# A change to a kernel

A Trainium2 kernel in Tile. Each change is traced through the code before it is run; then its result is given, and at the end why.

## The inputs

From the reference program:

~~~python
D_MODEL = 1024
BATCH = 1
SEQ = 256
DEPTH = 2
DEC_BATCH = 1
DEC_SEQ = 256
PAST_LEN = 128
MLA_HEADS = 8
MLA_Q_LORA = 384
MLA_KV_LORA = 256
MLA_NOPE = 64
MLA_ROPE = 32
MLA_V = 64
MLA_QK = MLA_NOPE + MLA_ROPE
ROPE_THETA = 10000.0
Q_BLOCK = 128
RG_WIDTH = 512
RG_BLOCKS = 8
RG_BW = RG_WIDTH // RG_BLOCKS
RG_CONV = 4
RG_C = 8.0
GDN_HEADS = 4
GDN_DK = 128
GDN_DV = 128
GDN_CONV = 4
GDN_CHUNK = 64
N_BRANCH = 3
BRANCH_WIDTH = 512
D_FF = 2816
FFN_CONV = 3
EPS = 1e-6
IN_SPLITS = (MLA_Q_LORA, MLA_KV_LORA + MLA_ROPE, RG_WIDTH, RG_WIDTH,
             GDN_HEADS * (2 * GDN_DK + GDN_DV), GDN_HEADS * GDN_DV,
             2 * GDN_HEADS, 2 * GDN_HEADS, N_BRANCH * D_MODEL)
N_IN = sum(IN_SPLITS)
kernel_name = 'hybrid_mla_rglru_gdn_encoder'
~~~

The reference program's inputs, by name, type and shape:

~~~text
x_prompt: float32 [1, 256, 1024]
x_sample: float32 [1, 256, 1024]
c_prompt: float32 [1, 1024]
c_sample: float32 [1, 1024]
ln1_g: float32 [2, 1024]
w_mod: float32 [2, 1024, 6144]
b_mod: float32 [2, 6144]
w_in: float32 [2, 1024, 6832]
mla_q_norm_g: float32 [2, 384]
mla_w_uq: float32 [2, 384, 768]
mla_kv_norm_g: float32 [2, 256]
mla_w_ukv: float32 [2, 256, 1024]
rg_conv_w: float32 [2, 4, 512]
rg_conv_b: float32 [2, 512]
rg_w_a: float32 [2, 2, 8, 64, 64]
rg_b_a: float32 [2, 2, 512]
rg_w_i: float32 [2, 2, 8, 64, 64]
rg_b_i: float32 [2, 2, 512]
rg_lam: float32 [2, 2, 512]
gdn_conv_w: float32 [2, 4, 1536]
gdn_a_log: float32 [2, 2, 4]
gdn_dt_bias: float32 [2, 2, 4]
gdn_norm_g: float32 [2, 128]
w_branch: float32 [2, 3, 512, 1024]
w_out: float32 [2, 1024, 1024]
ln2_g: float32 [2, 1024]
ffn_w_up: float32 [2, 1024, 5632]
ffn_conv_w: float32 [2, 3, 5632]
ffn_conv_b: float32 [2, 5632]
ffn_w_down: float32 [2, 2816, 1024]
final_norm_g: float32 [1024]
~~~

## The kernel

This version passes the check below. Parts that the changes do not touch are left out, as marked.

~~~python
from contextlib import ExitStack
import numpy as np
import concourse.bass as bass
import concourse.tile as tile
from concourse import mybir
F32 = mybir.dt.float32
F32R = mybir.dt.float32r
BF16 = mybir.dt.bfloat16
AF = mybir.ActivationFunctionType
ALU = mybir.AluOpType
AX = mybir.AxisListType
PSUM = bass.MemoryType.PSUM
DRAM = bass.MemoryType.DRAM
P = 128
T = 512
S = 256
DM = 1024
DEPTH = 2
NFF = 22
# ... lines 20 to 26 stand in the diff
    o += [("uq", j) for j in range(6)] + [("uk", j) for j in range(4)] + [("pad",), ("uv",)]
    o += [("gate", 0, d) for d in range(8)] + [("br", 0, d) for d in range(8)]
    o += [("close",)]
    o += gdn(1)
    o += [("x", 0), ("x", 1), ("g", 0), ("b", 0), ("x", 2), ("g", 1), ("b", 1), ("x", 3), ("g", 2)]
    o += gdn(2)
    o += [("b", 2), ("g", 3), ("b", 3)]
    for d in range(8):
        o += [("gate", 1, d), ("br", 1, d)]
        if d == 3:
            o += gdn(3)
    o += [("z", h) for h in range(4)]
    o += [("gate", 2, d) for d in range(8)] + [("br", 2, d) for d in range(8)]
    o += [("close2",), ("out3",)] + [("out", d) for d in range(3, 8)]
# ... lines 41 to 47 stand in the diff
NU = sum(SIZE[j[0]] for j in JOBS)
NCH = -(-NU // UC)
PV = {}
_n = 0
for _name, _w in [("ln1_g", 8), ("ln2_g", 8), ("b_mod", 48), ("q_norm_g", 3), ("kv_norm_g", 2),
                  ("rg_conv_w", 16), ("rg_conv_b", 4), ("rg_b_a", 8), ("rg_b_i", 8), ("rg_lam", 8),
                  ("gdn_conv_w", 48), ("gdn_norm_g", 1), ("ffn_conv_w", 132), ("ffn_conv_b", 44),
                  ("a_log", 8), ("dt_bias", 8)]:
    PV[_name] = (_n, _w)
    _n += _w
NPV = _n
CC = {}
_n = 0
for _name, _w in [("ident", 128), ("ones", 128), ("incf", 128), ("incb", 128), ("strf", 128),
# ... lines 62 to 65 left out
def constants():
    c = np.zeros((P, NCC), np.float32)
    def put(name, a):
        o, w = CC[name]
        c[:, o:o + w] = a
    m = np.arange(P)[:, None]
    i = np.arange(P)[None, :]
    put("ident", m == i)
    put("ones", 1.0)
    put("incf", m <= i)
    put("incb", m >= i)
    put("strf", m > i)
    put("strb", m < i)
# ... lines 79 to 85 left out
    put("sel", sel)
    inv = (1.0 / (np.float32(10000.0) ** (np.arange(0, 32, 2, dtype=np.float32) / np.float32(32)))).astype(np.float32)
    ang = (np.arange(S, dtype=np.float32)[None, :] * inv[:, None]).astype(np.float32)
    cos, sin = np.cos(ang), np.sin(ang)
    scale = np.float32(96.0 ** -0.5)
    rope = np.zeros((P, 3, S), np.float32)
    rope[:, 0] = np.tile(cos, (8, 1)) * scale
# ... lines 93 to 105 left out
class Event:
    def __init__(self, drv):
        self.drv, self.t = drv, None
    def set(self, delay=0.0):
        self.t = self.drv.now + delay
class Driver:
    def __init__(self):
        self.now = 0.0
        self.tasks = []
        self.spare = []
    def event(self):
        return Event(self)
    def spawn(self, gen):
        self.tasks.append([self.now, gen])
        self.poll()
# ... lines 121 to 133 left out
    def until(self, ev):
        while not self._ready(ev):
            before = self.now, len(self.tasks)
            ran = False
            for task in list(self.tasks):
                if task in self.tasks and self._ready(task[0]):
                    self._step(task, self.tasks)
                    ran = True
            if ran:
                continue
            if self.spare:
                task = self.spare[0]
                self._step(task, self.spare)
                continue
            wakes = [w[0].t if isinstance(w[0], Event) else w[0] for w in self.tasks] + [ev.t]
            wakes = [w for w in wakes if w is not None and w > self.now]
            assert wakes, "nothing to wait for"
            self.now = min(wakes)
    def drain_spare(self):
        while self.spare:
            self._step(self.spare[0], self.spare)
    def finish(self):
        while self.tasks:
            ev = self.event()
# ... lines 158 to 161 left out
class Tensor:
    def __init__(self, pe, drv):
        self.pe, self.drv = pe, drv
    def matmul(self, out, lhsT, rhs, **kw):
        n = rhs.free_size()
        if lhsT.dtype == F32:
            m = lhsT.free_size()
            t = max(4 * 0.42 * n, 1.06 * m) * (m / 128.0 if m < 128 else 1.0)
        else:
            t = max(0.42 * n, 107.0)
        self.drv.now += t * 1e-3
        return self.pe.matmul(out, lhsT, rhs, **kw)
    def transpose(self, out, in_, ident):
        self.drv.now += 0.11
        return self.pe.transpose(out, in_, ident)
def body(tc, xT, cT, wall, wmod, pvec, fng, cst, neg, rope, xinit, yT, dbg=None):
# ... lines 178 to 182 left out
def _body(es, tc, nc, xT, cT, wall, wmod, pvec, fng, cst, neg, rope, xinit, yT, dbg):
    V, A, G = nc.vector, nc.scalar, nc.gpsimd
    drv = Driver()
    PE = Tensor(nc.tensor, drv)
    depth = pvec.shape[1]
    cp = es.enter_context(tc.tile_pool(name="const", bufs=1))
    xp = es.enter_context(tc.tile_pool(name="xm", bufs=8))
    hp = es.enter_context(tc.tile_pool(name="h", bufs=1))
    wp = es.enter_context(tc.tile_pool(name="w", bufs=2))
    sp = es.enter_context(tc.tile_pool(name="small", bufs=1))
    mm = es.enter_context(tc.tile_pool(name="mm", bufs=3, space=PSUM))
    aux = es.enter_context(tc.tile_pool(name="aux", bufs=5, space=PSUM))
# ... lines 195 to 200 left out
    pv = cp.tile([P, depth, NPV], F32, name="pv")
    nc.scalar.dma_start(pv, pvec)
    fg = cp.tile([P, 8], F32, name="fg")
    nc.scalar.dma_start(fg, fng)
    csil = cp.tile([P, 8, 32], F32, name="csil")
    ident, ones = C("ident"), C("ones")
# ... lines 207 to 215 left out
    epsc = {EPS: column(EPS, "eps1"), 4 * EPS: column(4 * EPS, "eps4")}
    tiny = column(1e-30, "tiny")
    dx = [dp.tile([8, P, 32], F32, name=f"dx{i}", tag=f"dx{i}", bufs=1) for i in range(2)]
    def debug(name, ap):
        if dbg is None or name not in dbg:
            return
        o = nc.dram_tensor("dbg_" + name, tuple(ap.shape), F32, kind="ExternalOutput").ap()
        nc.sync.dma_start(o, ap)
    def mul(out, a, b, eng=None):
        (eng or V).tensor_tensor(out, a, b, ALU.mult)
    def add(out, a, b, eng=None):
        (eng or V).tensor_tensor(out, a, b, ALU.add)
    def sub(out, a, b, eng=None):
        (eng or V).tensor_tensor(out, a, b, ALU.subtract)
    def stt(out, a, s, b, op0, op1):
        V.scalar_tensor_tensor(out, a, s, b, op0, op1)
    def f32(ap):
        return ap.bitcast(F32)
    def split(x, hi, lo, pool=False):
        if pool:
            G.tensor_scalar(hi, x, 1.0, 0.0, ALU.mult, ALU.add)
        else:
            A.copy(hi, x)
        sub(lo, x, f32(hi))
    def aux_tile(shape=(P, T), name="aux"):
        return aux.tile(list(shape), F32, name=name, tag="aux")
    def bc(ap, n):
# ... lines 243 to 267 stand in the diff
            sub(wl, raw, f32(wh))
            state["piece"] = (wh, wl)
        wh, wl = state["piece"]
        o = (u % UC) * P
        state["u"] = u + 1
        return wh[:, o:o + P], wl[:, o:o + P]
    def bank():
        return mm.tile([P, T], F32, name="mm_" + state["job"], tag="mm")
    def mm3(ps, w, x, first, last):
        PE.matmul(ps, w[0], x[0], start=first, stop=False)
        PE.matmul(ps, w[0], x[1], start=False, stop=False)
        PE.matmul(ps, w[1], x[0], start=False, stop=last)
    def gemm(xs):
        ps = bank()
        for k, x in enumerate(xs):
# ... lines 283 to 336 stand in the diff
    def softplus(out, x, n):
        e = sp.tile([P, 32], F32, name="spe", tag="spe")[:, 0:n]
        z = sp.tile([P, 32], F32, name="spz", tag="spz")[:, 0:n]
        q = sp.tile([P, 32], F32, name="spq", tag="spq")[:, 0:n]
        V.tensor_scalar(e, x, -1.0, None, ALU.mult)
        V.tensor_tensor(e, e, x, ALU.min)
        A.activation(e, e, AF.Exp)
        V.tensor_scalar(z, e, 2.0, None, ALU.add)
        V.reciprocal(z, z)
        mul(z, z, e)
        mul(e, z, z)
        V.tensor_scalar(q, e, 1.0 / 19, 1.0 / 17, ALU.mult, ALU.add)
        for d in (15, 13, 11, 9, 7, 5, 3, 1):
            mul(q, q, e)
            V.tensor_scalar(q, q, 1.0 / d, None, ALU.add)
        stt(q, q, 2.0, z, ALU.mult, ALU.mult)
        stt(out, x, 0.0, q, ALU.max, ALU.add)
    def setup(l):
        def pcol(name):
            o, w = PV[name]
            return pv[:, l, o:o + w]
        d = {}
        t = sp.tile([P, 8], F32, name="p_sp", tag="p_sp", bufs=2)
        nl = sp.tile([P, 8], F32, name="p_nl", tag="p_nl", bufs=2)
# ... lines 361 to 364 left out
        t = sp.tile([P, 16], F32, name="p_hb", tag="p_hb", bufs=2)
        o, _ = PV["rg_b_a"]
        V.tensor_scalar(t, pv[:, l, o:o + 16], 0.5, None, ALU.mult)
        d["hb"] = t
        t = sp.tile([P, 1], F32, name="p_ng", tag="p_ng", bufs=2)
        V.tensor_scalar(t, pcol("gdn_norm_g"), 0.5, None, ALU.mult)
        d["ng"] = t
        t = sp.tile([P, 8], F32, name="p_ea", tag="p_ea", bufs=2)
        A.activation(t, pcol("a_log"), AF.Exp)
# ... lines 374 to 376 left out
    def conv(dst, ps, w, bias, lo):
        if bias is None:
            A.activation(dst, ps, AF.Copy, scale=w[lo])
        else:
            A.activation(dst, ps, AF.Identity, bias=bias, scale=w[lo])
        d3, p3 = halves(dst), halves(ps)
        for k in range(len(w)):
            s = k - lo
            if s < 0:
# ... lines 386 to 401 stand in the diff
            out.append((hh, hl))
            debug(f"h{which}_{k}_{l}", t)
        return out
    def square_sum(x, acc, k, pool, tag, bufs):
        if k == 0:
            A.activation(acc, x, AF.Square)
        else:
# ... lines 409 to 414 stand in the diff
        drv.until(ev)
    def run(gen):
        for _ in gen:
            pass
    xs = []
    with tc.tile_pool(name="start", bufs=1) as stp:
        negs = stp.tile([P, 2, P], F32, name="negs")
        nc.scalar.dma_start(negs, neg)
        for d in range(2):
            V.tensor_copy(negm[d], negs[:, d, :])
        zero = stp.tile([P, 8, 32], F32, name="zero")
        G.memset(zero, 0.0)
# ... lines 427 to 454 stand in the diff
        def pcol(name, i=None):
            o, w = PV[name]
            return pv[:, l, o:o + w] if i is None else pv[:, l, o + i:o + i + 1]
        stack = ExitStack()
# ... lines 459 to 465 stand in the diff
        ev_cq, ev_ckv, ev_q, ev_mla = (drv.event() for _ in range(4))
        lr = {"raws": [], "acc": None}
        Kt = mp.tile([96, 8, T], F32, name="Kt", tag="Kt")
        Qt = mp.tile([96, 8, T], F32, name="Qt", tag="Qt")
        Vt = mp.tile([P, 4, T], F32, name="Vt", tag="Vt")
        rt_ = mp.tile([P, 3, S], F32, name="rope", tag="rope")
        nc.scalar.dma_start(rt_, rope)
        def rep2(ap):
            return ap.unsqueeze(1).to_broadcast([ap.shape[0], 2, S])
        def key_rope(misc):
            rk = rt_[:, 2, :]
            kr1 = mp.tile([32, T], F32, name="kr1", tag="m2", bufs=M2)
            kr2 = mp.tile([32, T], F32, name="kr2", tag="m2", bufs=M2)
            mul(halves(kr1), halves(misc[0:32]), rep2(rk[0:32]))
            mul(halves(kr2), halves(misc[32:64]), rep2(rk[32:64]))
            add(Kt[64:96, 0, :], kr1, kr2)
            for hd in range(1, 8):
                G.tensor_scalar(Kt[64:96, hd, :], Kt[64:96, 0, :], 1.0, 0.0, ALU.mult, ALU.add)
        def low_rank_in(ps, i, n, gname, out, ev):
            if i == 0:
                lr["raws"] = []
                lr["acc"] = mp.tile([P, T], F32, name="lracc", tag="m2", bufs=M2)
            t = mp.tile([P, T], F32, name="lr", tag="m2", bufs=M2)
            A.copy(t, ps)
            square_sum(t, lr["acc"], i, mp, "m2", M2)
            lr["raws"].append(t)
            if i == n - 1:
                drv.spawn(low_rank(lr["raws"], lr["acc"], n, gname, out, ev))
        def low_rank(raws, acc, n, gname, out, ev):
            yield 3.0
            r = rstd(acc, n * P, EPS)
            for i in range(n):
                stt(raws[i], raws[i], pcol(gname, i), r, ALU.mult, ALU.mult)
# ... lines 499 to 501 left out
                out.append((ch, cl))
            ev.set(8.0 + 1.8 * n)
        def query(j):
            if j == 0:
                drv.until(ev_cq)
            ps = gemm(cq)
            if j < 4:
                A.activation(Qt[0:64, 2 * j, :], ps[0:64], AF.Copy, scale=96.0 ** -0.5)
                A.activation(Qt[0:64, 2 * j + 1, :], ps[64:128], AF.Copy, scale=96.0 ** -0.5)
                return
            cosq, sinq = rep2(rt_[:, 0, :]), rep2(rt_[:, 1, :])
            a = mp.tile([P, T], F32, name="ra", tag="m2", bufs=M2)
            b = mp.tile([P, T], F32, name="rb", tag="m2", bufs=M2)
            mul(halves(a), halves(ps), cosq)
            mul(halves(b), halves(ps), sinq)
            lr["rope", j] = (a, b)
            if j == 5:
                (a, at), (b, bt) = lr["rope", 4], lr["rope", 5]
# ... lines 520 to 527 stand in the diff
            for k in range(2):
                first = unit()
                assert (state["u"] - 1) % 4 == 0
                o = ((state["u"] - 1) % UC) * P
                ws.append((state["piece"][0][:, o:o + T], state["piece"][1][:, o:o + T]))
                for _ in range(3):
                    unit()
            for t in range(4):
                ps = bank()
                sl = slice(t * P, (t + 1) * P)
                for k in range(2):
                    wh, wl = ws[k]
                    ch, cl = ckv[k]
                    PE.matmul(ps, ch[:, sl], wh, start=(k == 0), stop=False)
                    PE.matmul(ps, ch[:, sl], wl, start=False, stop=False)
                    PE.matmul(ps, cl[:, sl], wh, start=False, stop=(k == 1))
                    drv.poll()
                A.copy(Vt[:, t, :], ps)
        def attend(pairs):
            yield ev_q
            for j in pairs:
# ... lines 549 to 551 left out
                for g in range(2):
                    po = aux_tile((P, S), "att_o")
                    for e in range(2):
                        hd = 2 * j + e
                        ps = aux_tile((P, 2, S), "att_s")
                        for qb in range(2):
                            PE.matmul(ps[:, qb, :], Qt[:, hd, g * S + qb * P:g * S + (qb + 1) * P],
                                      Kt[:, hd, g * S:(g + 1) * S], start=True, stop=True)
                        st = mp.tile([P, 8], F32, name="st", tag="st", bufs=4)
                        V.tensor_reduce(st[:, 0:2], ps, AX.X, ALU.max, negate=True)
                        pt = mp.tile([P, 2, S], F32, name="pt", tag="m2", bufs=M2)
                        for qb in range(2):
                            A.activation(pt[:, qb, :], ps[:, qb, :], AF.Exp, bias=st[:, qb:qb + 1],
# ... lines 565 to 568 left out
                        yield 4.5
                        px = aux_tile((P, 2, S), "att_t")
# ... lines 571 to 576 left out
                        for kb in range(2):
                            PE.matmul(po[64 * e:64 * e + 64, :], Vt[:, 2 * g + kb, hd * 64:hd * 64 + 64],
                                      pT[:, kb, :], start=(kb == 0), stop=(kb == 1),
                                      tile_position=(0, 64 * e))
# ... lines 581 to 586 left out
        def rg_in(i):
            o, _ = PV["rg_conv_w"]
# ... lines 589 to 598 left out
        def rg_gate(i):
# ... lines 600 to 602 left out
            sq = ap.tile([P, T], F32, name="gsq", tag="rt", bufs=RT)
# ... lines 604 to 609 left out
        def rg_scan(i):
# ... lines 611 to 613 left out
            for d in range(2):
# ... lines 615 to 625 left out
                A.activation(a, s, AF.Exp, scale=-1.0)
                A.activation(s, s, AF.Tanh)
                A.activation(m, a, AF.Square)
                stt(m, m, 1.0, s, ALU.add, ALU.mult)
                f = 0 if d == 0 else S - 1
                V.memset(m[:, f::S], 1.0)
                V.memset(a[:, f::S], 0.0)
                A.activation(m, m, AF.Sqrt, bias=tiny, scale=0.0625)
                mul(u, u, m)
                if d == 0:
                    V.tensor_tensor_scan(s, a, u, 0.0, ALU.mult, ALU.add)
                else:
                    V.tensor_tensor_scan(s[:, ::-1], a[:, ::-1], u[:, ::-1], 0.0, ALU.mult, ALU.add)
                hs.append(s)
            add(hs[0], hs[0], hs[1])
            mul(xc, hs[0], gls[i])
            debug(f"org{i}_{l}", xc)
            split(xc, xh, xl, pool=True)
            o_rg.append((xh, xl))
            rev["all"] = drv.event()
            rev["all"].set(20.0)
        tg = {}
        def gate(b, d):
            ps = gemm(h)
# ... lines 650 to 654 left out
            A.activation(t, ps, AF.Tanh, scale=0.5)
            tg[b, d] = t
        def branch(b, d):
            if d == 0:
                drv.until((ev_mla, rev.get("all"), gdn.ev_o)[b])
            ps = gemm((o_mla, o_rg, gdn.o)[b])
            t = tg[b, d]
            stt(t, t, 1.0, ps, ALU.add, ALU.mult)
            if b:
                add(mixed[d], mixed[d], t)
            debug(f"mix{b}_{d}_{l}", mixed[d])
        def out_row(ps, d):
            xr = op_.tile([P, T], F32, name="xr", tag="xr", bufs=2)
            nc.scalar.dma_start(xr, xdram[:, d, :])
            t = xp.tile([P, T], F32, name="x", tag="x")
# ... lines 670 to 676 stand in the diff
        def up(ps, n):
            ow, _ = PV["ffn_conv_w"]
            j, e = n // 2, n % 2
            i = e * NFF + j
            t = fp.tile([P, T], F32, name="cv", tag="t", bufs=FT)
            conv(t, ps, [pv[:, l, ow + 44 * k + i:ow + 44 * k + i + 1] for k in range(3)],
                 pcol("ffn_conv_b", i), 1)
            uv.append(t)
            if e == 0:
                return
            sg = fp.tile([P, T], F32, name="sg", tag="t", bufs=FT)
            A.activation(sg, uv[1], AF.Tanh, scale=0.5)
            stt(sg, sg, 1.0, uv[1], ALU.add, ALU.mult)
            mul(sg, sg, uv[0])
            ah = fp.tile([P, T], F32R, name="ah", tag="ah", bufs=NFF)
            al = fp.tile([P, T], F32R, name="al", tag="al", bufs=NFF)
            split(sg, ah, al)
            acts.append((ah, al))
            uv.clear()
        last = l + 1 == depth
# ... lines 697 to 714 stand in the diff
                drv.spawn(gdn.part(k[1], ix[0], gemm(h)))
            elif k == "uq":
                query(ix[0])
            elif k == "uk":
                j = ix[0]
                if j == 0:
                    drv.until(ev_ckv)
                ps = gemm(ckv)
                A.copy(Kt[0:64, 2 * j, :], ps[0:64])
                V.tensor_copy(Kt[0:64, 2 * j + 1, :], ps[64:128])
            elif k == "pad":
                unit(), unit()
            elif k == "uv":
# ... lines 728 to 730 left out
                drv.spawn(attend((0, 1)))
                drv.spawn(attend((2, 3)))
            elif k == "gate":
                gate(*ix)
            elif k == "br":
                branch(*ix)
            elif k == "close":
                for t in range(8):
                    debug(f"K{t}_{l}", Kt[:, t, :])
                    debug(f"Q{t}_{l}", Qt[:, t, :])
                mstack.close()
                RT = 9
                ap = stack.enter_context(tc.tile_pool(name="rg", bufs=1))
                gdn.g2 = stack.enter_context(tc.tile_pool(name="g2", bufs=1))
                for hd in range(4):
                    drv.spawn(gdn.solve(hd))
            elif k == "x":
                rg_in(*ix)
            elif k == "g":
                rg_gate(*ix)
            elif k == "b":
                rg_scan(*ix)
            elif k == "z":
                hd = ix[0]
                ps = gemm(h)
                zt = ap.tile([P, T], F32, name="zt", tag="rt", bufs=RT)
                A.activation(zt, ps, AF.Tanh, scale=0.5)
                stt(zt, zt, 1.0, ps, ALU.add, ALU.mult)
                oh = ap.tile([P, T], F32R, name="goh", tag="xch", bufs=4)
                ol = ap.tile([P, T], F32R, name="gol", tag="xcl", bufs=4)
                gdn.gated(hd, zt, oh, ol)
            elif k == "close2":
                stack.close()
                ostack = ExitStack()
                op_ = ostack.enter_context(tc.tile_pool(name="outp", bufs=1))
                ms_ = []
                for d in range(8):
                    mh = op_.tile([P, T], F32R, name="mh", tag="mh", bufs=8)
                    ml = op_.tile([P, T], F32R, name="ml", tag="ml", bufs=8)
# ... lines 770 to 824 stand in the diff
                nc.sync.dma_start(yT[:, d, :], y)
        fstack.close()
class GDN:
    def __init__(self, nc, tc, env):
        self.__dict__.update(env)
        self.nc, self.tc = nc, tc
        self.heads = {}
        self.o = []
        self.ev_g, self.ev_o = self.drv.event(), self.drv.event()
        self.ev_k = [self.drv.event() for _ in range(4)]
        self.ev_on = [self.drv.event() for _ in range(4)]
        self.ev_free = [self.drv.event() for _ in range(4)]
        self.ev_a = [self.drv.event() for _ in range(4)]
        self.cw = [[self.pv[:, self.l, PV["gdn_conv_w"][0] + 12 * k + i:PV["gdn_conv_w"][0] + 12 * k + i + 1]
                    for k in range(4)] for i in range(12)]
    def gates(self, ab):
        V, A, G, PE = self.V, self.A, self.G, self.PE
        g1, C = self.g1, self.C
        yield 1.5
        ps = self.aux_tile((P, 4, 80), "gates")
# ... lines 845 to 851 left out
        V.tensor_tensor(al, ps[:, :, 64:72], dtb, ALU.add)
        A.activation(self.beta, ps[:, :, 72:80], AF.Tanh, scale=0.5)
        V.tensor_scalar(self.beta, self.beta, 0.5, 0.5, ALU.mult, ALU.add)
# ... lines 855 to 857 left out
        yield 9.0
        pc = self.aux_tile((P, 4, 16), "gates")
        for k, (m, d) in enumerate((("incf", 0), ("incb", 1), ("strf", 0), ("strb", 1))):
# ... lines 861 to 866 left out
        A.activation(ex, pc, AF.Exp)
# ... lines 868 to 878 left out
    def part(self, what, h, ps):
        V, A, G, PE = self.V, self.A, self.G, self.PE
# ... lines 881 to 885 left out
        hd = self.heads[h]
# ... lines 887 to 889 left out
        A.activation(s, c, AF.Tanh, scale=0.5)
# ... lines 891 to 901 left out
        slot = "kq".index(what)
# ... lines 903 to 919 left out
    def solve(self, h):
# ... lines 921 to 925 left out
        nc, V, A, G, PE = self.nc, self.V, self.A, self.G, self.PE
        g2, C = self.g2, self.C
        hd = self.heads[h]
# ... lines 929 to 962 left out
        at = E
        for u in range(2):
            pg = self.aux_tile((P, 2, 2, P), "gdn_gram")
            for v in range(2):
                sl = slice((2 * u + v) * P, (2 * u + v + 1) * P)
# ... lines 968 to 1016 left out
        for d in range(2):
            for t in range(4):
                for q in qs:
                    PE.matmul(pw[q, d, t, :], B[d][q, t, q], W[q, 0, d, t, :], start=True, stop=True,
                              tile_position=(q.start, q.start))
# ... lines 1022 to 1026 left out
        for d in range(2):
            for t in range(4):
                for q in qs:
                    PE.matmul(pw[q, 0, d, t, :], W[q, 1, d, t, :], vs[q, d, t, :], start=True, stop=True,
                              tile_position=(q.start, q.start))
                    PE.matmul(pw[q, 1, d, t, :], vs[q, d, t, :], W[q, 1, d, t, :], start=True, stop=True,
                              tile_position=(q.start, q.start))
# ... lines 1034 to 1037 left out
        for t in range(4):
            for p in range(2):
                a, b = qs[2 * p], qs[2 * p + 1]
                PE.matmul(pv_[b, t, :], B[0][a, t, b], W[a, 0, 0, t, :], start=True, stop=True,
                          tile_position=(a.start, b.start))
                PE.matmul(pv_[a, t, :], B[1][b, t, a], W[b, 0, 1, t, :], start=True, stop=True,
                          tile_position=(b.start, a.start))
# ... lines 1045 to 1053 left out
        py = self.aux_tile((P, 4, 32), "gdn_l32")
        for t in range(4):
            for p in range(2):
                a, b = qs[2 * p], qs[2 * p + 1]
                c = a if p else b
                PE.matmul(px[c, t, :], W[c, 1, p, t, :], vs[c, t, :], start=True, stop=True,
                          tile_position=(c.start, c.start))
                PE.matmul(py[a, t, :], vs[b, t, :], W[b, 1, 0, t, :], start=True, stop=True,
                          tile_position=(b.start, a.start))
                PE.matmul(py[b, t, :], vs[a, t, :], W[a, 1, 1, t, :], start=True, stop=True,
                          tile_position=(a.start, b.start))
# ... lines 1065 to 1079 left out
        py = self.aux_tile((P, 4, 64), "gdn_l64")
# ... lines 1081 to 1118 left out
        PE.matmul(po, self.zb, self.zb.unsqueeze(1).to_broadcast([P, 4, P]), start=True, stop=False,
                  skip_group_check=True)
# ... lines 1121 to 1128 left out
        on = g2.tile([P, T], F32, name="on", tag="on", bufs=4)
        pof = po.rearrange("p t n -> p (t n)")
        sq = g2.tile([P, T], F32, name="osq", tag="r", bufs=2)
# ... lines 1132 to 1138 left out
    def gated(self, h, zt, oh, ol):
        def task():
# ... lines 1141 to 1143 left out
            self.debug(f"ogdn{h}_{self.l}", on)
            self.split(on, oh, ol)
            self.o.append((oh, ol))
            if len(self.o) == 4:
                self.ev_o.set(9.0)
        self.drv.spawn(task())
# ... lines 1150 to 1152 left out
def pack(inp):
    f = {k: np.asarray(v) for k, v in inp.items()}
    depth = f["w_in"].shape[0]
    x = np.concatenate([f["x_prompt"][0], f["x_sample"][0]], 0)
    xT = x.T.reshape(8, P, T).transpose(1, 0, 2)
    c = np.concatenate([f["c_prompt"], f["c_sample"]], 0)
    cT = np.zeros((P, 8, 32), np.float32)
    cT[:, :, 0:2] = c.T.reshape(8, P, 2).transpose(1, 0, 2)
    wall = np.zeros((depth, NCH * UC, P, P), np.float32)
    pvec = np.zeros((P, depth, NPV), np.float32)
    wmod = np.zeros((depth, 12, 4, P, 2, T), np.float32)
    for l in range(depth):
        wi = f["w_in"][l]
        misc = np.zeros((DM, P), np.float32)
        misc[:, 0:32] = wi[:, 640:672]
        misc[:, 32:48] = wi[:, 656:672]
        misc[:, 48:64] = wi[:, 640:656]
        misc[:, 64:80] = wi[:, 3744:3760]
        seg = {"mla": _units(np.concatenate([misc, wi[:, 0:640]], 1)), "gdn": _units(wi[:, 1696:3232]),
               "x": _units(wi[:, 672:1184]), "g": _units(wi[:, 1184:1696]), "z": _units(wi[:, 3232:3744]),
               "gate": _units(wi[:, 3760:]), "out": _units(f["w_out"][l]), "down": _units(f["ffn_w_down"][l])}
        uq = f["mla_w_uq"][l].reshape(384, 8, 96)
        seg["uq"] = _units(np.concatenate([uq[:, :, 0:64].reshape(384, 512), uq[:, :, 64:80].reshape(384, P),
                                           uq[:, :, 80:96].reshape(384, P)], 1))
        ukv = f["mla_w_ukv"][l].reshape(256, 8, 128)
        seg["uk"] = _units(ukv[:, :, 0:64].reshape(256, 512))
        uv = ukv[:, :, 64:128].reshape(2, P, 4, P).transpose(0, 2, 1, 3).reshape(8, P, P)
        br = [_units(f["w_branch"][l, b]) for b in range(3)]
        up = _units(f["ffn_w_up"][l]).reshape(2, NFF, 8, P, P).transpose(1, 0, 2, 3, 4).reshape(2 * NFF, 8, P, P)
        blk = np.zeros((4, 2, 2, P, P), np.float32)
        for e, nm in enumerate(("rg_w_a", "rg_w_i")):
            w = f[nm][l].reshape(2, 4, 2, 64, 64)
            for s in range(2):
                blk[:, :, e, 64 * s:64 * s + 64, 64 * s:64 * s + 64] = w[:, :, s].transpose(1, 0, 2, 3)
        def side(w):
# ... lines 1188 to 1199 stand in the diff
                w = seg["gate"][8 * ix[0] + ix[1]]
            elif k == "br":
                w = br[ix[0]][ix[1]]
            elif k == "b":
                w = blk[ix[0]]
            elif k == "uv":
                w = uv
            elif k == "out3":
                w = side(seg["out"])
            elif k == "up3":
                w = side(up)
            elif k == "up":
                w = up[ix[0]]
            elif SIZE[k] and k != "pad":
                w = seg[k][ix[0]]
            n = SIZE[k]
            if n and k != "pad":
                wall[l, u:u + n] = w.reshape(n, P, P)
            u += n
        wmod[l] = f["w_mod"][l].reshape(4, 2, P, 12, T).transpose(3, 0, 2, 1, 4)
        def put(name, a):
            o, w = PV[name]
            pvec[:, l, o:o + w] = a
        ch = lambda v: np.asarray(v).reshape(-1, P).T
        put("ln1_g", ch(f["ln1_g"][l]))
        put("ln2_g", ch(f["ln2_g"][l]))
        put("b_mod", ch(f["b_mod"][l]))
        put("q_norm_g", ch(f["mla_q_norm_g"][l]))
        put("kv_norm_g", ch(f["mla_kv_norm_g"][l]))
        for nm in ("rg_conv_w", "rg_conv_b", "rg_b_a", "rg_b_i", "rg_lam", "gdn_conv_w", "gdn_norm_g",
                   "ffn_conv_w", "ffn_conv_b"):
            put(nm, ch(f[nm][l]))
        put("a_log", np.broadcast_to(f["gdn_a_log"][l].reshape(1, 8), (P, 8)))
        put("dt_bias", np.broadcast_to(f["gdn_dt_bias"][l].reshape(1, 8), (P, 8)))
    wall = wall.reshape(depth, NCH, UC, P, P).transpose(0, 1, 3, 2, 4).reshape(depth, NCH, P, UC * P)
    wmod = wmod.reshape(depth, 12, 4, P, 2 * T)
    fng = f["final_norm_g"].reshape(8, P).T
    return dict(xT=xT, cT=cT, wall=wall, wmod=wmod, pvec=pvec, fng=fng, **constants())
def kernel(**inputs):
# ... lines 1239 to 1242 left out
    for name, a in pack(inputs).items():
        a = np.ascontiguousarray(a)
        arrays[f"in_{name}_dram"] = a
        args.append(nc.dram_tensor(f"in_{name}_dram", a.shape, mybir.dt.from_np(a.dtype), kind="ExternalInput").ap())
    args.append(nc.dram_tensor("out_0_dram", (P, 8, T), F32, kind="ExternalOutput").ap())
# ... lines 1248 to 1252 left out
~~~

## The check

Each version is built for the chip and then run in the instruction-level simulator with its race detector on. The run must end, and the outputs must be finite and agree with the reference within bounds. A version can fail by a data race, a semaphore race, a deadlock, NaN or inf, wrong values, a read of memory that it has not written, or a refusal by the build. The simulator fills memory that was never written with NaN and refuses most reads of bytes that still belong to an earlier tile. Tile gives a tile its slot at its first write; tiles of one tag take their slots in the order in which the code first writes them, while other ready work may be reordered; a deadlock over slots is found when the kernel is built. The race detector takes semaphore waits and drains, with what follows from them, as order. Queue order serves between TensorE's matmuls and transposes, except in the row-tile case below; on another engine it does not order a compute instruction's write after an earlier compute instruction's read, whatever the distance. It also counts as data races, when nothing orders them, two engines on one PSUM bank and 32-partition quadrant, reads included; two matmuls from different row tiles of one tiling mode into one bank and quadrant; and two Pool instructions in which different Q7 cores both read or both write the same 16 partitions, the cores being counted from each operand's start partition. A wait on an engine's compute instruction covers its earlier compute instructions. Most reads of SBUF or PSUM bytes last written under another tensor's name are refused, padding included.

## Change 1, to the kernel above

~~~diff
--- before.py
+++ after.py
@@ -20,7 +20,7 @@
 EPS = 1e-6
 UC = 8
 def jobs():
-    o = [("in3",), ("q", 2), ("kv", 0), ("kv", 1)]
+    o = [("in6",)]
     def gdn(h):
         return [("gq", h), ("gk", h), ("gv", h)]
     o += gdn(0)
@@ -41,7 +41,7 @@
     o += [("up3",)] + [("up", j) for j in range(3, 2 * NFF)]
     o += [("down", d) for d in range(8)]
     return o
-SIZE = {"in3": 24, "q": 8, "kv": 8, "gq": 8, "gk": 8, "gv": 8, "uq": 3, "uk": 2, "pad": 2, "uv": 8,
+SIZE = {"in6": 48, "gq": 8, "gk": 8, "gv": 8, "uq": 3, "uk": 2, "pad": 2, "uv": 8,
         "gate": 8, "br": 4, "x": 8, "g": 8, "b": 4, "z": 8, "out3": 24, "out": 8, "up3": 24, "up": 8,
         "down": NFF, "close": 0, "close2": 0}
 JOBS = jobs()
@@ -243,25 +243,37 @@
         return ap.unsqueeze(len(ap.shape)).to_broadcast(list(ap.shape) + [n])
     def halves(ap):
         return ap.rearrange("p (g s) -> p g s", g=2)
+    def rstd_of(ps, n, eps, mulb=1.0, parts=1):
+        r = sp.tile([P, T], F32, name="rstd", tag="rn", bufs=2)
+        t = sp.tile([P, T], F32, name="rstdt", tag="rn", bufs=2)
+        w = T // parts
+        sl = [slice(i * w, i * w + w) for i in range(parts)]
+        for c in sl:
+            A.activation(r[:, c], ps[:, c], AF.Ln, bias=epsc[eps], scale=1.0 / n)
+        for c in sl:
+            A.activation(r[:, c], r[:, c], AF.Exp, scale=-0.5)
+            stt(t[:, c], ps[:, c], n * eps, r[:, c], ALU.add, ALU.mult)
+            stt(t[:, c], t[:, c], -0.5 * mulb / n, r[:, c], ALU.mult, ALU.mult)
+            stt(r[:, c], t[:, c], 1.5 * mulb, r[:, c], ALU.add, ALU.mult)
+        return r
     def rstd(sq, n, eps, mulb=1.0):
         ps = aux_tile(name="ssq")
         PE.matmul(ps, ones, sq, start=True, stop=True)
-        r = sp.tile([P, T], F32, name="rstd", tag="rn", bufs=2)
-        t = sp.tile([P, T], F32, name="rstdt", tag="rn", bufs=2)
-        A.activation(r, ps, AF.Ln, bias=epsc[eps], scale=1.0 / n)
-        A.activation(r, r, AF.Exp, scale=-0.5)
-        stt(t, ps, n * eps, r, ALU.add, ALU.mult)
-        mul(t, t, r)
-        V.tensor_scalar(t, t, -0.5 * mulb / n, 1.5 * mulb, ALU.mult, ALU.add)
-        mul(r, r, t)
-        return r
+        return rstd_of(ps, n, eps, mulb)
     NRAW = 3
     state = {"l": 0, "u": 0, "piece": None, "job": ""}
+    ahead = {}
+    def prefetch(c, l=None):
+        l = state["l"] if l is None else l
+        if (l, c) not in ahead:
+            raw = wp.tile([P, UC * P], F32, name="raw", tag="raw", bufs=NRAW)
+            nc.sync.dma_start(raw, wall[l, c])
+            ahead[l, c] = raw
     def unit():
         u = state["u"]
         if u % UC == 0:
-            raw = wp.tile([P, UC * P], F32, name="raw", tag="raw", bufs=NRAW)
-            nc.sync.dma_start(raw, wall[state["l"], u // UC])
+            prefetch(u // UC)
+            raw = ahead.pop((state["l"], u // UC))
             wh = wp.tile([P, UC * P], F32R, name="wh", tag="wh", bufs=2)
             wl = wp.tile([P, UC * P], F32R, name="wl", tag="wl", bufs=2)
             A.copy(wh, raw)
@@ -283,54 +295,60 @@
             mm3(ps, unit(), x, k == 0, k == len(xs) - 1)
             drv.poll()
         return ps
-    def gemm3(xs):
-        pss = [bank() for _ in range(3)]
+    def gemms(xs, n):
+        pss = [bank() if i < 3 else aux_tile(name="mm_" + state["job"]) for i in range(n)]
         for k, x in enumerate(xs):
             for ps in pss:
                 mm3(ps, unit(), x, k == 0, k == len(xs) - 1)
             drv.poll()
         return pss
     mods = {}
-    def mod_gen(l, which, pace, done=None):
-        if l >= depth:
-            return
+    loaded = {}
+    def preload(l, blocks, tile_of):
+        for b in blocks:
+            for k in range(0, 8, 2):
+                loaded[l, b, k] = tile_of(b, k)
+    def mod_gen(l, blocks, pace, done=None):
         if l not in mods:
             mods[l] = (sp.tile([P, 48, 2], F32, name="modT", tag="modT", bufs=2),
                        sp.tile([P, 4, 8, 2], F32, name="modA", tag="modA", bufs=2))
         modT, modA = mods[l]
-        def select(b, ev):
+        wait_sel = []
+        def select():
+            b, ev = wait_sel.pop()
             ps2 = aux_tile((P, 4, 2), "mod2")
             for i in range(4):
                 PE.matmul(ps2[:, i, :], ev[:, i * P:(i + 1) * P], C("sel"), start=True, stop=True)
             o, _ = PV["b_mod"]
-            V.tensor_tensor(modT[:, 4 * b:4 * b + 4, :], ps2, bc(pv[:, l, o + 4 * b:o + 4 * b + 4], 2), ALU.add)
-            if b % 2:
-                w = b // 2
-                m = modT[:, 8 * w:8 * w + 8, :]
-                if w in (1, 4):
-                    o, _ = PV["ln1_g" if w == 1 else "ln2_g"]
-                    stt(modA[:, 0 if w == 1 else 1], m, 1.0, bc(pv[:, l, o:o + 8], 2), ALU.add, ALU.mult)
-                if w in (2, 5):
-                    V.tensor_scalar(modA[:, 2 if w == 2 else 3], m, 0.5, None, ALU.mult)
-        for w in which:
-            for b in (2 * w, 2 * w + 1):
-                ps = aux_tile(name="mod")
-                for k2 in range(4):
-                    if pace is None:
-                        raw = state["mod_raw"].pop(0)
-                    else:
-                        raw = wp.tile([P, UC * P], F32, name="raw", tag="raw", bufs=NRAW)
-                        nc.sync.dma_start(raw, wmod[l, b, k2])
-                        yield pace
-                    for e in range(2):
-                        q = 2 * (k2 % 2) + e
-                        PE.matmul(ps[32 * q:32 * q + 32, :], csil[:, 2 * k2 + e, :],
-                                  raw[:, e * T:(e + 1) * T], start=(k2 < 2), stop=(k2 >= 2),
-                                  tile_position=(0, 32 * q))
-                ev = sp.tile([P, T], F32, name="modev", tag="modev", bufs=1)
-                A.copy(ev, ps)
-                yield 1.5
-                select(b, ev)
+            m = modT[:, 4 * b:4 * b + 4, :]
+            V.tensor_tensor(m, ps2, bc(pv[:, l, o + 4 * b:o + 4 * b + 4], 2), ALU.add)
+            w, c = b // 2, slice(4 * (b % 2), 4 * (b % 2) + 4)
+            if w in (1, 4):
+                o, _ = PV["ln1_g" if w == 1 else "ln2_g"]
+                stt(modA[:, 0 if w == 1 else 1, c], m, 1.0, bc(pv[:, l, o + c.start:o + c.stop], 2), ALU.add, ALU.mult)
+            if w in (2, 5):
+                V.tensor_scalar(modA[:, 2 if w == 2 else 3, c], m, 0.5, None, ALU.mult)
+        for b in blocks:
+            ps = aux_tile(name="mod")
+            for k in range(0, 8, 2):
+                raw = loaded.pop((l, b, k), None)
+                if raw is None:
+                    raw = wp.tile([P, UC * P], F32, name="raw", tag="raw", bufs=NRAW)
+                    nc.sync.dma_start(raw, wmod[l, b, k // 2])
+                    yield pace
+                for e in range(2):
+                    q = (k + e) % 4
+                    src = raw[e] if isinstance(raw, tuple) else raw[:, e * T:(e + 1) * T]
+                    PE.matmul(ps[32 * q:32 * q + 32, :], csil[:, k + e, :], src, start=(k < 4), stop=(k >= 4),
+                              tile_position=(0, 32 * q))
+                if k == 2 and wait_sel:
+                    select()
+                yield 0.0
+            ev = sp.tile([P, T], F32, name="modev", tag="modev", bufs=1)
+            A.copy(ev, ps)
+            wait_sel.append((b, ev))
+        yield 1.5
+        select()
         if done is not None:
             done.set(1.5)
     prm = {}
@@ -386,16 +404,16 @@
                 stt(d3[:, :, -s:], p3[:, :, :S + s], w[k], d3[:, :, -s:], ALU.mult, ALU.add)
             elif s > 0:
                 stt(d3[:, :, :S - s], p3[:, :, s:], w[k], d3[:, :, :S - s], ALU.mult, ALU.add)
-    def modulated(l, which, xs, acc, pool, tag, bufs):
-        r = rstd(acc, DM, EPS)
+    def modulated(l, which, xs, r, pool, tag, bufs):
         modT, modA = mods[l]
         out = []
         for k in range(8):
             t = pool.tile([P, T], F32, name="hn", tag=tag, bufs=bufs)
             mul(t, xs[k], r)
-            for g in range(2):
-                A.activation(t[:, g * S:(g + 1) * S], t[:, g * S:(g + 1) * S], AF.Identity,
-                             bias=modT[:, 24 * which + k, g:g + 1], scale=modA[:, which, k, g:g + 1])
+            A.activation(t[:, 0:S], t[:, 0:S], AF.Identity, bias=modT[:, 24 * which + k, 0:1],
+                         scale=modA[:, which, k, 0:1])
+            V.tensor_scalar(t[:, S:T], t[:, S:T], modA[:, which, k, 1:2], modT[:, 24 * which + k, 1:2],
+                            ALU.mult, ALU.add)
             hh = hp.tile([P, T], F32R, name=f"hh{k}", tag=f"hh{k}")
             hl = hp.tile([P, T], F32R, name=f"hl{k}", tag=f"hl{k}")
             split(t, hh, hl, pool=True)
@@ -409,6 +427,21 @@
             t = pool.tile([P, T], F32, name="sq", tag=tag, bufs=bufs)
             A.activation(t, x, AF.Square)
             add(acc, acc, t)
+    class Squares:
+        def __init__(self, pool, tag, bufs):
+            self.pool, self.tag, self.bufs = pool, tag, bufs
+            self.acc = pool.tile([P, T], F32, name="acc", tag="acc")
+        def put(self, x, k):
+            if k < 7:
+                square_sum(x, self.acc, k, self.pool, self.tag, self.bufs)
+                return
+            self.ps = aux_tile(name="ssq")
+            PE.matmul(self.ps, ones, self.acc, start=True, stop=False)
+            self.t = self.pool.tile([P, T], F32, name="sq", tag=self.tag, bufs=self.bufs)
+            A.activation(self.t, x, AF.Square)
+        def rstd(self):
+            PE.matmul(self.ps, ones, self.t, start=False, stop=True)
+            return rstd_of(self.ps, DM, EPS, 1.0, 2)
     def wait(us):
         ev = drv.event()
         ev.set(us)
@@ -427,28 +460,38 @@
         for t in dx:
             nc.scalar.dma_start(t.rearrange("t p c -> p t c"), zero)
         c_raw = stp.tile([P, 8, 32], F32, name="c_raw")
-        nc.scalar.dma_start(c_raw, cT)
+        nc.sync.dma_start(c_raw, cT)
         t1 = stp.tile([P, 8, 32], F32, name="c_t")
         A.activation(t1, c_raw, AF.Tanh, scale=0.5)
         V.tensor_scalar(t1, t1, 0.5, 0.5, ALU.mult, ALU.add)
         mul(csil, t1, c_raw)
-        acc = stp.tile([P, T], F32, name="acc", tag="acc")
-        state["mod_raw"] = []
-        for b in range(4):
-            for k2 in range(4):
-                raw = stp.tile([P, UC * P], F32, name="mraw", tag="mraw", bufs=16)
-                nc.sync.dma_start(raw, wmod[0, b, k2])
-                state["mod_raw"].append(raw)
+        def mraw(b, k):
+            raw = stp.tile([P, UC * P], F32, name="mraw", tag="mraw", bufs=16)
+            nc.sync.dma_start(raw, wmod[0, b, k // 2])
+            return raw
         for k in range(8):
             t = xp.tile([P, T], F32, name="x", tag="x")
-            nc.scalar.dma_start(t, xT[:, k, :])
+            nc.sync.dma_start(t, xT[:, k, :])
             xs.append(t)
-            square_sum(t, acc, k, stp, "t", 6)
-        run(mod_gen(0, (0, 1), None))
+        order = (0, 2, 1, 3)
+        preload(0, order[:2], mraw)
+        for c in range(NRAW):
+            prefetch(c, 0)
+        preload(0, order[2:], mraw)
+        ssq = aux_tile(name="ssq")
+        for k in range(8):
+            t = stp.tile([P, T], F32, name="sq", tag="t", bufs=6)
+            if k % 2:
+                mul(t, xs[k], xs[k])
+            else:
+                A.activation(t, xs[k], AF.Square)
+            PE.matmul(ssq, ones, t, start=(k == 0), stop=(k == 7))
+        r = rstd_of(ssq, DM, EPS, 1.0, 2)
+        run(mod_gen(0, order, 0.0))
         setup(0)
-        h = modulated(0, 0, xs, acc, stp, "t", 6)
+        h = modulated(0, 0, xs, r, stp, "t", 6)
+    drv.spawn(mod_gen(0, tuple(range(4, 10)), 3.0))
     xdram = xT
-    drv.spawn(mod_gen(0, (2, 3, 4, 5), 3.0))
     for l in range(depth):
         state["l"], state["u"] = l, 0
         pr = prm[l]
@@ -459,7 +502,7 @@
         g1 = stack.enter_context(tc.tile_pool(name="g1", bufs=1))
         mstack = ExitStack()
         mp = mstack.enter_context(tc.tile_pool(name="mla", bufs=1))
-        M2 = 7
+        M2 = 9
         gdn = GDN(nc, tc, locals())
         mixed = [None] * 8
         cq, ckv, o_mla = [], [], []
@@ -520,8 +563,8 @@
                 sub(a, a, bt)
                 add(b, b, at)
                 for hd in range(8):
-                    nc.sync.dma_start(Qt[64:80, hd, :], a[16 * hd:16 * hd + 16])
-                    nc.sync.dma_start(Qt[80:96, hd, :], b[16 * hd:16 * hd + 16])
+                    nc.scalar.dma_start(Qt[64:80, hd, :], a[16 * hd:16 * hd + 16])
+                    nc.scalar.dma_start(Qt[80:96, hd, :], b[16 * hd:16 * hd + 16])
                 ev_q.set(11.0)
         def values():
             ws = []
@@ -670,7 +713,7 @@
             for g in range(2):
                 stt(t[:, g * S:(g + 1) * S], ps[:, g * S:(g + 1) * S], modA[:, 2, d, g:g + 1],
                     xr[:, g * S:(g + 1) * S], ALU.mult, ALU.add)
-            square_sum(t, acc, d, op_, "t", 6)
+            sq.put(t, d)
             x1.append(t)
             debug(f"x1_{d}_{l}", t)
         acts, uv = [], []
@@ -697,18 +740,16 @@
         for job in JOBS:
             k, *ix = job
             state["job"] = k
-            if k == "in3":
-                misc, q0, q1 = gemm3(h)
+            if k == "in6":
+                misc, q0, q1, q2, k0, k1 = gemms(h, 6)
                 ab = g1.tile([P, T], F32, name="ab", tag="gc", bufs=2)
                 A.copy(ab[0:80], misc[0:80])
                 drv.spawn(gdn.gates(ab))
                 key_rope(misc)
-                low_rank_in(q0, 0, 3, "q_norm_g", cq, ev_cq)
-                low_rank_in(q1, 1, 3, "q_norm_g", cq, ev_cq)
-            elif k == "q":
-                low_rank_in(gemm(h), ix[0], 3, "q_norm_g", cq, ev_cq)
-            elif k == "kv":
-                low_rank_in(gemm(h), ix[0], 2, "kv_norm_g", ckv, ev_ckv)
+                for i, ps in enumerate((q0, q1, q2)):
+                    low_rank_in(ps, i, 3, "q_norm_g", cq, ev_cq)
+                for i, ps in enumerate((k0, k1)):
+                    low_rank_in(ps, i, 2, "kv_norm_g", ckv, ev_ckv)
             elif k in ("gq", "gk", "gv"):
                 if k == "gq" and ix[0] >= 2:
                     drv.until(gdn.ev_free[ix[0] - 2])
@@ -770,55 +811,76 @@
                     split(mixed[d], mh, ml)
                     ms_.append((mh, ml))
                 modT, modA = mods[l]
-                acc = op_.tile([P, T], F32, name="acc2", tag="acc2")
+                sq = Squares(op_, "t", 6)
                 x1 = []
+                def oraw(b, k):
+                    raw = op_.tile([P, UC * P], F32, name="oraw", tag="oraw", bufs=OM * 4)
+                    nc.sync.dma_start(raw, wmod[b // 12, b % 12, k // 2])
+                    return raw
+                late = (10, 11) if last else (10, 11, 12, 13)
+                OM = len(late)
+                for b in late:
+                    preload(b // 12 + l, (b % 12,), lambda _, k: oraw(b + 12 * l, k))
+                    drv.spare.append([0.0, mod_gen(b // 12 + l, (b % 12,), 0.0)])
             elif k == "out3":
-                for d, ps in enumerate(gemm3(ms_)):
+                for d, ps in enumerate(gemms(ms_, 3)):
                     out_row(ps, d)
             elif k == "out":
                 out_row(gemm(ms_), ix[0])
                 if ix[0] == 7:
-                    wait(3.0)
-                    h2 = modulated(l, 1, x1, acc, op_, "t", 6)
+                    wait(2.5)
+                    h2 = modulated(l, 1, x1, sq.rstd(), op_, "t", 6)
+                    wait(7.5)
+                    drv.drain_spare()
                     ostack.close()
                     fstack = ExitStack()
                     FT = 6
                     fp = fstack.enter_context(tc.tile_pool(name="ffn", bufs=1))
-                    wait(8.0)
             elif k == "up3":
-                for n, ps in enumerate(gemm3(h2)):
+                for n, ps in enumerate(gemms(h2, 3)):
                     up(ps, n)
                 if not last:
-                    ev_mod = drv.event()
-                    drv.spawn(mod_gen(l + 1, (0, 1, 2, 3, 4, 5), 4.0, ev_mod))
+                    drv.spawn(mod_gen(l + 1, (2, 3), 4.0))
             elif k == "up":
                 up(gemm(h2), ix[0])
             elif k == "down":
                 d = ix[0]
                 if d == 0:
-                    acc = fp.tile([P, T], F32, name="acc3", tag="acc3")
+                    sq = Squares(fp, "t", FT)
                     if not last:
                         setup(l + 1)
                         xdram = dp.tile([P, 8, T], F32, name="xdram", tag="xdram")
+                        def hraw(b, k):
+                            half = []
+                            for e in range(2):
+                                tag = ("hh%d", "hl%d")[b % 2] % (k + e)
+                                t = hp.tile([P, T], F32, name="hraw", tag=tag)
+                                nc.sync.dma_start(t, wmod[l + 1, b, k // 2][:, e * T:(e + 1) * T])
+                                half.append(t)
+                            return tuple(half)
+                        preload(l + 1, (4, 5), hraw)
                     xs = []
                 ps = gemm(acts)
                 t = x1[d]
                 for g in range(2):
                     stt(t[:, g * S:(g + 1) * S], ps[:, g * S:(g + 1) * S], modA[:, 3, d, g:g + 1],
                         t[:, g * S:(g + 1) * S], ALU.mult, ALU.add)
-                square_sum(t, acc, d, fp, "t", FT)
+                sq.put(t, d)
                 xs.append(t)
                 debug(f"x2_{d}_{l}", t)
                 if not last:
                     nc.scalar.dma_start(xdram[:, d, :], t)
+        if not last:
+            drv.spare.append([0.0, mod_gen(l + 1, (4, 5), 0.0)])
         wait(2.5)
+        r = sq.rstd()
         if not last:
-            drv.until(ev_mod)
-            h = modulated(l + 1, 0, xs, acc, fp, "t", FT)
-            wait(8.0)
+            drv.drain_spare()
+            h = modulated(l + 1, 0, xs, r, fp, "t", FT)
+            wait(7.5)
+            drv.spawn(mod_gen(l + 1, tuple(range(6, 10)), 3.0))
         else:
             drv.finish()
-            r = rstd(acc, DM, EPS)
             for d in range(8):
                 y = fp.tile([P, T], F32, name="y", tag="t", bufs=FT)
                 stt(y, xs[d], fg[:, d:d + 1], r, ALU.mult, ALU.mult)
@@ -1188,12 +1250,8 @@
             return w[:3].transpose(1, 0, 2, 3)
         u = 0
         for k, *ix in JOBS:
-            if k == "in3":
-                w = side(seg["mla"])
-            elif k == "q":
-                w = seg["mla"][1 + ix[0]]
-            elif k == "kv":
-                w = seg["mla"][4 + ix[0]]
+            if k == "in6":
+                w = seg["mla"].transpose(1, 0, 2, 3)
             elif k in ("gq", "gk", "gv"):
                 w = seg["gdn"][4 * "qkv".index(k[1]) + ix[0]]
             elif k == "gate":
~~~

### Trace

1. Hunks in order.
- `jobs`/`SIZE`: `in3`, `q`, `kv` become `in6`, 48 units.
- `rstd_of`: tag `rn`, bufs 2, optional column parts. `prefetch`/`ahead`: tag `raw`, 3 slots.
- `gemms`: up to 3 `mm` banks, then `aux` (5 banks).
- `mod_gen`: block lists, `loaded` tiles, `select` deferred into the next block; `modev` bufs 1.
- `modulated`: takes `r`; second half moves to V. `Squares`: last square goes to PSUM separately.
- Start: loads on sync, PSUM sum of squares, order (0, 2, 1, 3), three chunks prefetched, `mod_gen` 4..9 spawned.
- `M2` 7 to 9; Qt rope DMAs go to the scalar queue.
- `close2`: `oraw` tiles and spare generators. `out` 7: new waits and a drain. `up3`: blocks 2, 3.
- `down`: `hraw` under the `hh`/`hl` tags. Layer end: spare 4, 5, drain, spawn 6..9. `pack` follows `in6`.

2. Weight order. Old units: 24+8+8+8 = 48; `in6` is 48, so every later unit offset and `values`' `% 4` assertion keep their place. `seg["mla"]` holds 128+640 = 768 columns, 6 groups by 8 k. `transpose(1, 0, 2, 3)` gives k outer, group inner; `gemms` walks `for k`, then `for ps`. Groups are misc, q0..q2 (384 columns), k0, k1 (256), as unpacked. This closes.

3. Do `gemms(h, 6)` and the polled tasks overrun `aux`? It holds q2, k0, k1 in three aux banks. `mod_gen` holds one `mod`, and at `k == 2` of its first block `wait_sel` is empty, so no `mod2`: four of five. A preceding `mod` bank has its `A.copy(ev, ps)` already emitted, so any wait on it ends without a later PE instruction. `gates` and `low_rank` are spawned only after the six groups stop, and their new banks wait for A reads of q2, k0, k1 that depend on no later matmul. No cycle.

4. Tag `raw` at start. Chunks 0, 1, 2 fill the three slots; then the spawned `mod_gen` writes a fourth raw before unit 0 has read chunk 0. Can that lock? Unit 0 pops `ahead[0, 0]` and issues `A.copy(wh, raw)` and the subtract, needing no new sync DMA. They free the slot, and the fourth DMA goes. After six units (about 3.9 us) the poll emits the matmuls for k = 0, and the next poll asks for the k = 2 raw; the slot of k = 0 or of chunk 1 serves it. Chunk 3 (unit 24) comes later in tag order, with the earlier chunks all read. This closes.

5. `mod_gen` arithmetic. k = 0, 2, 4, 6 gives q = (0,1), (2,3), (0,1), (2,3), start for k < 4, stop after; `csil[:, k + e]` matches `wmod[.., k // 2]` half e. All lie on row tile 0, in different column quadrants. `select` for block b runs at k = 2 of the next block, before the next `A.copy(ev, ps)`, so one `modev` slot suffices for one generator. Two generators at once could contend; spare entries are stepped one at a time through `spare[0]`, and each has one block or the sequence (4, 5). The spawned (2, 3) takes 8 raws at 4 us against 41 `up` gemms and 8 `down` gemms of 22 units, so it ends before the spare (4, 5).

6. Modulation coverage with `ev_mod` gone. `modulated(l + 1, 0)` reads modT 0..7 (blocks 0, 1, late entries 12 and 13) and modA[0] (blocks 2, 3, step 5). `out_row` reads modA[2], blocks 4, 5: spawned at layer 0, drained at layer 1. `h2` reads modT 24..31 and modA[1], blocks 6 to 9, spawned at about 3 us per raw long before. `down` reads modA[3], blocks 10, 11, drained at `out` 7. `oraw(b + 12 * l, k)` for l = 0, b = 12 gives wmod[1, 0]; for l = 1, b = 10 it gives wmod[1, 10]. `preload` calls the lambda inside the same trip, so b is not stale. Each half of modA is written through slice `c` with matching [P,4,2] operands.

7. `rstd_of` algebra: t = (s + n·eps)·r, then t·(-0.5·mulb/n)·r, then (t + 1.5·mulb)·r, equal to the removed lines. `Squares`: k = 0..6 accumulate, k = 7 adds `ones` times its square into the same bank with start False, so the sum is complete. Between those two matmuls spare work writes other aux banks only. `r` stays live across `drain_spare` or `finish`; mod generators use no `rn`. Closed for mod work; what else `finish` runs at that point is stepped out by earlier waits.

8. `hraw`: tags `hh0..7` and `hl0..7` with one slot each. Order per tag is h2, hraw, next h. h2's last readers are the `up` gemms, already emitted; hraw's readers are emitted by `drain_spare` before `modulated` writes h. Size is 2048 B either way, and each half is DMA-written under its own tile before its matmul. Closes.

9. `m2`: the live chain is lracc + 3 lr, then lracc + 2 lr, before either `low_rank` runs (yield 3.0): 7, plus one `sq` temporary, 8 of 9. M2 = 9 covers it. Space grows 4096 B in `mla`; that phase's total cannot be formed, since `g1` lines are left out.

10. Space at `close2`, layer 0. op_: mh and ml 32768, xr 4096, t 12288, acc 2048, oraw 16·4096 = 65536; 116736. Fixed: x 16384, h 32768, w 12288+16384 = 28672, small about 8200 (rn 4096, modev 2048, modT 768, modA 512, the rest small). Sum 202760. Const: pv 2·354·4 = 2832, csil 1024, the six visible 128-column constants 3072, the BF16 tiles `negm`, `identb` and `zb` 1024, fg 32: near 7984. That makes 210744 against about 208 KiB; about 2100 B remain for constants in left-out lines. It fits on the printed lines, with a thin margin that stays unresolved. `OM = len(late)` shrinks it at layer 1.

11. Closing of pools: `drain_spare` precedes `ostack.close()`, so every `oraw` read is emitted first. The oraw DMAs wait for readers in the closed `rg`/`g2` pools; those depend on no later sync DMA.

12. Engine legality: V `tensor_scalar` takes two [P,1] fp32 scalars in SBUF, which the Trainium skill page on VectorE allows. `stt` in `rstd_of` reads one PSUM input only, within the PSUM page's limit of one. Qt DMAs from the scalar queue are plain copies with no cast. Start: x, csil and squares are all written before their reads; `ssq` is one group, k = 0..7.

13. Weighing. No order, slot or value fault follows from the printed lines. The riskiest new access is the fourth `raw` write behind three prefetched chunks, closed by `raw = ahead.pop(...)` with `A.copy(wh, raw)`. Next come the five aux banks in `in6`, which are exactly enough. The remaining doubt is SBUF space in `outp` (a build refusal), then a slot deadlock. A pass is forecast.

Verdict before the run: it passes the check (chance of passing: 76 in 100).

### Result

The version passed the check.

## Why change 1 passed

A near version deadlocked:

~~~text
DeadlockException: Deadlock detected!
Tile modev_1356 (needed by I-1357, InstTensorCopy from kernel.py::348) is waiting for a slot of tag 'modev' (without tag= or offset=, a tile's tag is its name) of pool 'small' (bufs=1); all of that tag's slots are held by modev_1351.
Tile raw_1487 (needed by I-1488, InstDMACopy from kernel.py::270) is waiting for a slot of tag 'raw' (without tag= or offset=, a tile's tag is its name) of pool 'w' (bufs=3); all of that tag's slots are held by raw_1354, raw_1405, raw_1462.
If the tiles on a line above must be live at the same time, raise bufs= for their tag or give some of them another tag.
  line 1307, in kernel: with tile.TileContext(nc) as tc:
~~~

From that version to this one:

~~~diff
--- before.py
+++ after.py
@@ -493,5 +493,4 @@
     drv.spawn(mod_gen(0, tuple(range(4, 10)), 3.0))
     xdram = xT
-    drv.spawn(mod_gen(0, (2, 3, 4, 5), 3.0))
     for l in range(depth):
         state["l"], state["u"] = l, 0
~~~

The delicate place is `modev`, a tag with `bufs=1`. `mod_gen` writes it with `A.copy(ev, ps)`, but the matmuls that read it now wait in `wait_sel` until `if k == 2 and wait_sel` in the next block. Within one generator that `select()` is written before the next `A.copy(ev, ps)`, so the slot is released in time. The line that keeps it right is the single `drv.spawn(mod_gen(0, tuple(range(4, 10)), 3.0))` ahead of the layer loop.

The near version also kept `drv.spawn(mod_gen(0, (2, 3, 4, 5), 3.0))`. Both generators then ran interleaved at the same pace, and one reached its copy while the other's `select()` was still unwritten. The message fits this: `modev_1356`, needed by I-1357, waits while `modev_1351` holds the only slot; that the two tiles belong to different generators is read from the code and the removed line. Likely the stalled copy also keeps later work from finishing, including the `select()` that would free the slot, so `raw_1354`, `raw_1405` and `raw_1462` stay held and `raw_1487` cannot start.

The rule is that a tag's slot frees only after its tile's last access, here its last read. In the kernel before the change, that spawn stood alone and `select(b, ev)` followed its own copy.

On a chip. No chip run of this version is shown, and a pass in the simulator leaves that open.

The trace in hindsight. Step 5 decided it: one `modev` slot suffices for one generator, while "Two generators at once could contend". The near run bears this out. Step 13 ranked the fourth `raw` write as the riskiest access instead; the near run's root was `modev`, with `raw` only the second line of its message. The 210744 bytes of step 10 add up, and the result settles its open doubt on space, as well as the slot doubt of step 13. Step 11, on readers in `rg` and `g2`, and the end of step 7, on what `finish` runs, rested on left-out lines or a guess.

To carry over. When a change defers the read of a `bufs=1` tile to a generator's later step, check every spawn and spare entry for a second live instance of that generator that could write the tag in between.
